# A change to a kernel

A Trainium2 kernel in raw Bass. Each change is traced through the code before it is run; then its result is given, and at the end why.

## The inputs

From the reference program:

~~~python
D_MODEL = 1024
BATCH = 1
SEQ = 256
DEPTH = 2
MIX_WIDTH = D_MODEL
DN_HEAD_DIM = 128
DN_WIDTH = D_MODEL // 2
DN_HEADS = DN_WIDTH // DN_HEAD_DIM
SB_HEAD_DIM = 64
SB_WIDTH = MIX_WIDTH - DN_WIDTH
SB_HEADS = SB_WIDTH // SB_HEAD_DIM
CONV_K = 4
CHUNK = 64
SB_BLOCK = 128
D_FF = 2816
N_EXPERTS = 8
TOP_K = 2
D_FF_EXPERT = 3584
N_DENSE = (DEPTH + 1) // 2
N_MOE = DEPTH // 2
EPS = 1e-6
IN_SPLITS = (DN_WIDTH, DN_WIDTH, DN_WIDTH, DN_WIDTH, DN_HEADS, DN_HEADS, SB_WIDTH, SB_WIDTH, SB_WIDTH)
P_IN = sum(IN_SPLITS)
kernel_name = "hybrid_deltanet_stickbreaking_moe"
_drawn_inputs = setup_inputs
def setup_inputs(seed: int = 0) -> dict:
    key = jax.random.key(seed)
    ks = jax.random.split(key, 19)
    def normal(k, shape, scale):
        return jax.random.normal(k, shape, jnp.float32) * scale
    def gain(k, shape):
        return 1.0 + 0.05 * jax.random.normal(k, shape, jnp.float32)
    x = normal(ks[0], (BATCH, SEQ, D_MODEL), 1.0)
    norm_mix_pre = gain(ks[1], (DEPTH, D_MODEL))
    norm_mix_post = gain(ks[2], (DEPTH, D_MODEL))
    norm_ffn_pre = gain(ks[3], (DEPTH, D_MODEL))
    norm_ffn_post = gain(ks[4], (DEPTH, D_MODEL))
    w_in = normal(ks[5], (DEPTH, D_MODEL, P_IN), D_MODEL ** -0.5)
    conv_w = normal(ks[6], (DEPTH, CONV_K, 3 * DN_WIDTH), CONV_K ** -0.5)
    dn_a_log = jnp.log(jax.random.uniform(ks[7], (DEPTH, DN_HEADS), jnp.float32, 1.0, 16.0))
    dt = jnp.exp(jax.random.uniform(ks[8], (DEPTH, DN_HEADS), jnp.float32, math.log(1e-3), math.log(1e-1)))
    dn_dt_bias = dt + jnp.log(-jnp.expm1(-dt))
    dn_norm_w = gain(ks[9], (DEPTH, DN_HEAD_DIM))
    sb_norm_w = gain(ks[10], (DEPTH, SB_HEAD_DIM))
    w_out = normal(ks[11], (DEPTH, MIX_WIDTH, D_MODEL), MIX_WIDTH ** -0.5)
    ffn_w_gate = normal(ks[12], (N_DENSE, D_MODEL, D_FF), D_MODEL ** -0.5)
    ffn_w_up = normal(ks[13], (N_DENSE, D_MODEL, D_FF), D_MODEL ** -0.5)
    ffn_w_down = normal(ks[14], (N_DENSE, D_FF, D_MODEL), D_FF ** -0.5)
    router_w = normal(ks[15], (N_MOE, D_MODEL, N_EXPERTS), D_MODEL ** -0.5)
    moe_w_gate = normal(ks[16], (N_MOE, N_EXPERTS, D_MODEL, D_FF_EXPERT), D_MODEL ** -0.5)
    moe_w_up = normal(ks[17], (N_MOE, N_EXPERTS, D_MODEL, D_FF_EXPERT), D_MODEL ** -0.5)
    moe_w_down = normal(ks[18], (N_MOE, N_EXPERTS, D_FF_EXPERT, D_MODEL), D_FF_EXPERT ** -0.5)
    return {"x": x, "norm_mix_pre": norm_mix_pre, "norm_mix_post": norm_mix_post,
            "norm_ffn_pre": norm_ffn_pre, "norm_ffn_post": norm_ffn_post, "w_in": w_in,
            "conv_w": conv_w, "dn_a_log": dn_a_log, "dn_dt_bias": dn_dt_bias, "dn_norm_w": dn_norm_w,
            "sb_norm_w": sb_norm_w, "w_out": w_out, "ffn_w_gate": ffn_w_gate, "ffn_w_up": ffn_w_up,
            "ffn_w_down": ffn_w_down, "router_w": router_w, "moe_w_gate": moe_w_gate,
            "moe_w_up": moe_w_up, "moe_w_down": moe_w_down}
def setup_inputs(seed=0):
    import zlib
    import numpy as np
    out = dict(_drawn_inputs(seed))
    spreads = {}
    factors = {}
    for name, (base, spread) in spreads.items():
        noise = np.random.default_rng([zlib.crc32(name.encode()), seed]).standard_normal(out[name].shape)
        drawn = base * np.exp(spread * noise) if base else spread * noise
        out[name] = __import__('jax').numpy.asarray(drawn.astype(out[name].dtype))
    for name, factor in factors.items():
        out[name] = (out[name] * factor).astype(out[name].dtype)
    return out
~~~

## The kernel

This version passes the check below. Parts that the changes do not touch are left out, as marked.

~~~python
from contextlib import ExitStack
import numpy as np
import concourse.bass as bass
from concourse import mybir
F32 = mybir.dt.float32
BF16 = mybir.dt.bfloat16
I32 = mybir.dt.int32
ALU = mybir.AluOpType
ACT = mybir.ActivationFunctionType
AX_X = mybir.AxisListType.X
P = 128
D = 1024
KD = D // P
T = 256
# ... lines 15 to 17 left out
DN_W = DN_H * DN_D
# ... lines 19 to 32 left out
MOE_TILES = (8, 8, 8, 4)
MOE_CH = len(MOE_TILES)
MOE_AT = tuple(sum(MOE_TILES[:c]) for c in range(MOE_CH))
N_CHUNK = 8 * MOE_CH
assert sum(MOE_TILES) * P == FF_E
C_BA = 4 * DN_W
C_Q = C_BA + 2 * DN_H
IN_RANGES = (((C_BA, C_Q), (0, 640)), ((640, 1408),), ((1408, 2048),),
             ((C_Q, C_Q + 512),), ((C_Q + 512, C_Q + 1024),), ((C_Q + 1024, C_Q + 1536),))
IN_WIDTH = tuple(sum(b - a for a, b in r) for r in IN_RANGES)
N_IN = len(IN_RANGES)
N_MIX = N_IN + 2
FIRST_FFN = N_MIX
FIRST_MIX = (0, N_MIX + FFN_CH)
FIRST_MOE = 2 * N_MIX + FFN_CH
UNIT = 2048
N_OWN = NSLOT * SLOT // UNIT
N_UNIT = N_OWN + 4
def unit_queue():
    units = []
    for q in range(N_CHUNK + 1):
        e, c = divmod(q, MOE_CH)
        if q < N_CHUNK:
            units += [("g", e, c, j) for j in range(MOE_TILES[c] // 2)]
        if q:
            e1, c1 = divmod(q - 1, MOE_CH)
            units += [("d", e1, c1, j) for j in range(MOE_TILES[c1] // 2)]
        if q < N_CHUNK:
            units += [("u", e, c, j) for j in range(MOE_TILES[c] // 2)]
    return units
UNITS = {u: n for n, u in enumerate(unit_queue())}
LAST_UNIT = {}
for _u, _n in UNITS.items():
    LAST_UNIT[_u[:3]] = _n
ROUND_UNITS = len(UNITS)
assert ROUND_UNITS % N_UNIT == 0
N_STEPS = 25
ROUTE_GD = 15
LEVELS = 7
C_ID = 0
C_UINC = C_ID + P
C_TRI = C_UINC + P
C_SB = C_TRI + P
C_LVL = C_SB + 3 * P
C_IOTA = C_LVL + LEVELS * P
C_W8 = C_IOTA + SLOTS
C_ALL = C_W8 + N_EXP
CONV_K = 4
CONV_T = 3 * DN_W // P
CONV_ROWS = DEPTH * CONV_K * CONV_T
R_MIX, R_FFN, R_DN, R_SB = 0, DEPTH * KD, 2 * DEPTH * KD, 2 * DEPTH * KD + DEPTH
NORM_ROWS = 2 * DEPTH * KD + 2 * DEPTH
def proj_steps():
    s = [("ba", 0, 0, 0)]
    for m in range(CONV_T):
        s.append(("conv", m, 0, 8 + m * P) if m < 5 else ("conv", m, 1, (m - 5) * P) if m < 11 else ("conv", m, 2, 0))
    s += [("z", 0, 2, P), ("z", 1, 2, P)]
    for i in range(4):
        s += [("sq", i, 3, i * P), ("sk", i, 4, i * P)]
    s += [("sv", 0, 5, 0), ("sv", 1, 5, 0)]
    return s
STEPS = proj_steps()
S_Z, S_SB, S_FILL = 13, 15, 18
def step_bank(n):
    return 4 + n % 4 if n < S_FILL else 7
BANK_PREV = {n: max((m for m in range(n) if step_bank(m) == step_bank(n)), default=None) for n in range(N_STEPS)}
LAST_STEP = {max(n for n, s in enumerate(STEPS) if s[2] == c): c for c in range(N_IN)}
def build(nc, x_in, consts, norm_mix_pre, norm_mix_post, norm_ffn_pre, norm_ffn_post, w_in, conv_w,
          dn_a_log, dn_dt_bias, dn_norm_w, sb_norm_w, w_out, ffn_gate, ffn_up, ffn_down, router_w,
          moe_gate, moe_up, moe_down, out):
    with ExitStack() as ctx:
        def sb(name, cols, dt=F32):
            return ctx.enter_context(nc.sbuf_tensor(name, [P, cols], dt))
        def sem(name):
            return ctx.enter_context(nc.semaphore(name))
# ... lines 108 to 118 left out
        late = sb("late", (N_UNIT - N_OWN) * UNIT + 512)
# ... lines 120 to 139 left out
        assert late_at[0] == late.shape[1]
        small = sb("small", 416)
        rounds_i = sb("rounds_i", 1, I32)
        def v3(t, a, lo=0, n=None):
            n = n or t.shape[1] - lo
# ... lines 145 to 183 left out
            at[0] += n
            return small[:, at[0] - n:at[0]]
        ssx, rsx, ssum = cols(2 * TT), cols(TT), cols(TT)
        mhalf = cols(16)
        negA = cols(2 * DN_H)
        nsum, rn = cols(16), cols(16)
        ba = cols(16)
        aa, sabs, sln, spl, g_log = cols(8), cols(8), cols(8), cols(8), cols(8)
        eb, beta = cols(8), cols(8)
        gsum = cols(16)
        gdiff, egl, kcoef = cols(4), cols(4), cols(4)
        eg, scoef, coefq, br = cols(8), cols(4), cols(8), cols(8)
        dss, drs = cols(8), cols(8)
        sss, srs = cols(16), cols(16)
        lg, sel1, sel2, lg2, cand, sel, gate, rank = (cols(16) for _ in range(8))
        m1, m2, mx, ge, gd, g1, g2 = (cols(2) for _ in range(7))
        cmax, cgt, ctwo = cols(1), cols(1), cols(1)
        cur_rank, cur_gate = cols(2 * TT), cols(2 * TT)
        assert at[0] <= 416
        rk, rq = rn[:, 0:8], rn[:, 8:16]
        ffn_hid = v3(LT_sb, 4)
        ffn_sg = v3(AT_sb, 4)
        moe_y = h_sb
        moe_yv = v3(h_sb, TT)
        xgT = [v3(wpost, KD, 0, KD * SLOTS), v3(AT_sb, KD, TT * SLOTS, KD * SLOTS)]
        onehot = [v3(AT_sb[:, :].bitcast(BF16), TT, j * TT * SLOTS, TT * SLOTS) for j in range(2)]
        h_part = [v3(b[:, :].bitcast(BF16), TT) for b in (DR_sb, SR, XT_sb)]
        h_rest = v3(BM, TT)
        ident_bf = sbe[:, 0:P // 2].bitcast(BF16)
        onehotT = [X_sb[0:SLOTS, j * T:(j + 1) * T] for j in range(2)]
        moe_sg = v3(BM, 8, 0, 8 * SLOTS)
        moe_hid = v3(LT_sb, 8, 0, 8 * SLOTS)
        y_tok = BM[0:SLOTS, D:2 * D]
        yT = v3(hT_sb, KD, 0, KD * SLOTS)
        ring_landed = [sem(f"ring_landed{i}") for i in range(NSLOT)]
        ring_used = sem("ring_used")
        unit_landed = [sem(f"unit_landed{i}") for i in range(N_UNIT)]
        unit_used = sem("unit_used")
        x_landed = [sem(f"x_landed{t}") for t in range(TT)]
        consts_landed, rows_landed, heads_landed, router_landed = (
            sem(n) for n in ("consts_landed", "rows_landed", "heads_landed", "router_landed"))
        wpost_landed, wpostf_landed, out_landed = (sem(n) for n in ("wpost_landed", "wpostf_landed", "out_landed"))
        params_ps, params_ready, half_ready, expA, negA_ready = (
            sem(n) for n in ("params_ps", "params_ready", "half_ready", "expA", "negA_ready"))
        ss_ready, rstd_mean, rstd_ready, h_dve, h_act = (
            sem(n) for n in ("ss_ready", "rstd_mean", "rstd_ready", "h_dve", "h_act"))
        hT_ps, hT_dve, hT_act = (sem(n) for n in ("hT_ps", "hT_dve", "hT_act"))
        proj_done, conv_base, conv_taps, conv_silu, qk_squares, z_gate, ba_copied, sb_copied = (
            sem(n) for n in ("proj_done", "conv_base", "conv_taps", "conv_silu", "qk_squares", "z_gate",
                             "ba_copied", "sb_copied"))
        norms_ps, norms_sum, norms_ready, v_ps, kT_ps = (
            sem(n) for n in ("norms_ps", "norms_sum", "norms_ready", "v_ps", "kT_ps"))
        gate_in, gate_exp, gates_ready, gcum_ps, gcum_ready, gexp_ready, coef_ready, bv_ready, kend_ready = (
            sem(n) for n in ("gate_in", "gate_exp", "gates_ready", "gcum_ps", "gcum_ready", "gexp_ready",
                             "coef_ready", "bv_ready", "kend_ready"))
        diag_ready, bc_ps, decay_in, decay_exp, decay_ready, betadecay_ready, kk_ps, LT_ready, AT_ready = (
            sem(n) for n in ("diag_ready", "bc_ps", "decay_in", "decay_exp", "decay_ready",
                             "betadecay_ready", "kk_ps", "LT_ready", "AT_ready"))
        BT_ready, M1_ps, M1_ready, XM_ps, XTM_ps, X_ready, XT_ready = (
            sem(n) for n in ("BT_ready", "M1_ps", "M1_ready", "XM_ps", "XTM_ps", "X_ready", "XT_ready"))
        vnew_ps, vnew_ready, state_ps, state_ready, ks_ps, rhs1_ready, dno_ps = (
            sem(n) for n in ("vnew_ps", "vnew_ready", "state_ps", "state_ready", "ks_ps", "rhs1_ready", "dno_ps"))
        dn_out, dn_rstd_in, dn_rstd, mixed_dn = (sem(n) for n in ("dn_out", "dn_rstd_in", "dn_rstd", "mixed_dn"))
        sbz_ps, sbz_ready, sb_soft, sb_softplus, sb_keep, sbc_ps, sb_expo, sb_weight, sb_wmask, sbo_ps = (
            sem(n) for n in ("sbz_ps", "sbz_ready", "sb_soft", "sb_softplus", "sb_keep", "sbc_ps", "sb_expo",
                             "sb_weight", "sb_wmask", "sbo_ps"))
        sb_sq, sb_ss, sb_rstd_in, sb_rstd, mixed_sb = (
            sem(n) for n in ("sb_sq", "sb_ss", "sb_rstd_in", "sb_rstd", "mixed_sb"))
        mixT_ps, mixT_dve, mixT_act = (sem(n) for n in ("mixT_ps", "mixT_dve", "mixT_act"))
        out_t0, ffn_t0, ident_landed = (sem(n) for n in ("out_t0", "ffn_t0", "ident_landed"))
        ba_landed, q01_landed = (sem(n) for n in ("ba_landed", "q01_landed"))
        part_ready, rest_ready, ident_ready = (sem(n) for n in ("part_ready", "rest_ready", "ident_ready"))
        post_ss, post_mean, post_rstd, post_w, x_ready = (
            sem(n) for n in ("post_ss", "post_mean", "post_rstd", "post_w", "x_ready"))
        gu_ps, sg_ready, hid_ready, down_done = (sem(n) for n in ("gu_ps", "sg_ready", "hid_ready", "down_done"))
        router_ps, route_step, route_exp, sel_ready, rank_ps, rounds_ready, moe_zero = (
            sem(n) for n in ("router_ps", "route_step", "route_exp", "sel_ready", "rank_ps", "rounds_ready",
                             "moe_zero"))
        cur_ready, onehot_ready, gather_ps, xg_ready, ohT_ps, ohT_ready = (
            sem(n) for n in ("cur_ready", "onehot_ready", "gather_ps", "xg_ready", "ohT_ps", "ohT_ready"))
        msg_ready, mhid_ready, y_act, y_dve, scatter_ps = (
            sem(n) for n in ("msg_ready", "mhid_ready", "y_act", "y_dve", "scatter_ps"))
        yT_act, yT_dve, yT_ps = (sem(n) for n in ("yT_act", "yT_dve", "yT_ps"))
        moe_acc = [sem(f"moe_acc{t}") for t in range(TT)]
        def bcl(ap, n):
            return ap.unsqueeze(2).broadcast_to([ap.shape[0], ap.shape[1], n])
        def bcm(ap, n):
            return ap.unsqueeze(1).broadcast_to([ap.shape[0], n, ap.shape[1]])
# ... lines 272 to 281 left out
        def unit_of(n):
            i = n % N_UNIT
# ... lines 284 to 290 left out
        def gate_ks(c, j):
            nk = 2 * 8 // MOE_TILES[c]
            return range(j * nk, (j + 1) * nk)
# ... lines 294 to 302 left out
        def per_round(r, n, a_round):
            return r * a_round + n
# ... lines 305 to 322 left out
        def half(h):
            return slice(h * 512, (h + 1) * 512)
# ... lines 325 to 332 left out
        def _(sp_):
            for t in range(TT):
                sp_.dma_start(xv[:, t, :], x_in[0, t * P:(t + 1) * P, :]).then_inc(x_landed[t], 16)
            def free_slot(n):
                if n >= NSLOT:
                    sp_.wait_ge(ring_used, n - NSLOT + 1)
            def load_rest_of_parameters():
                sp_.dma_start(rows[0:CONV_ROWS, 0:P], conv_w.rearrange("l k (t p) -> (l k t) p", p=P))\
                   .then_inc(rows_landed, 16)
                sp_.dma_start(rows[R_DN:R_DN + 2, P:2 * P], dn_norm_w).then_inc(rows_landed, 16)
                sp_.dma_start(rows[R_SB:R_SB + 2, P:P + SB_D], sb_norm_w).then_inc(rows_landed, 16)
                sp_.dma_start(rows[R_SB:R_SB + 2, P + SB_D:2 * P], sb_norm_w).then_inc(rows_landed, 16)
                sp_.dma_start(cst[:, P:C_ALL], consts[:, P:C_ALL]).then_inc(consts_landed, 16)
            def load_rows(n, ranges, src):
                free_slot(n)
                dst = in_cols(n, sum(b - a for a, b in ranges))
                src = src.rearrange("(k p) c -> p k c", p=P)
                at = 0
                if n == 0:
                    (a, b), (c, d) = ranges
                    sp_.dma_start(dst[:, :, 0:b - a], src[:, :, a:b]).then_inc(ba_landed, 16)
                    sp_.dma_start(dst[:, :, 8:8 + 2 * P], src[:, :, c:c + 2 * P]).then_inc(q01_landed, 16)
                    load_rest_of_parameters()
                    for lo, hi in ((0, 3), (3, 6), (6, KD)):
                        sp_.dma_start(dst[:, lo:hi, 8 + 2 * P:], src[:, lo:hi, c + 2 * P:d])\
                           .then_inc(ring_landed[0], 16)
                    return
                for i, (a, b) in enumerate(ranges):
                    cuts = (0, KD) if i < len(ranges) - 1 else (0, 4, KD) if len(ranges) > 1 else (0, 3, 6, KD)
                    for lo, hi in zip(cuts, cuts[1:]):
                        sp_.dma_start(dst[:, lo:hi, at:at + b - a], src[:, lo:hi, a:b])\
                           .then_inc(ring_landed[n % NSLOT], 16)
                    at += b - a
            def load_mixer(L):
                for c in range(N_IN):
                    load_rows(FIRST_MIX[L] + c, IN_RANGES[c], w_in[L])
                for h in range(2):
                    load_rows(FIRST_MIX[L] + N_IN + h, ((h * 512, (h + 1) * 512),), w_out[L])
            def load_ffn(n, wg, wu, wd):
                g, u, d = gate_up_down(n)
                s = ring_landed[n % NSLOT]
                sp_.dma_start(g, wg.rearrange("(k p) f -> p k f", p=P)).then_inc(s, 16)
                sp_.dma_start(u, wu.rearrange("(k p) f -> p k f", p=P)).then_inc(s, 16)
                sp_.dma_start(d, wd.rearrange("(i p) d -> p i d", p=P)).then_inc(s, 16)
            load_mixer(0)
            for c in range(FFN_CH):
                free_slot(FIRST_FFN + c)
                f = slice(c * FC, (c + 1) * FC)
                load_ffn(FIRST_FFN + c, ffn_gate[0][:, f], ffn_up[0][:, f], ffn_down[0][f, :])
            load_mixer(1)
            def first_free(n):
                if n < 6:
                    sp_.wait_ge(ring_used, FIRST_MOE - NSLOT + 1 + n // 3)
                elif n == 6:
                    sp_.wait_ge(dno_ps, DEPTH)
                    sp_.wait_ge(sb_ss, DEPTH * TT)
                elif n >= 10:
                    sp_.wait_ge(ring_used, FIRST_MOE - 1 + (n - 10) // 3)
            def moe_loads(r, first):
                for (kind, e, c, j), n in UNITS.items():
                    if first and n < N_UNIT:
                        first_free(n)
                    else:
                        sp_.wait_ge(unit_used, per_round(r, n - N_UNIT + 1, ROUND_UNITS))
                    if kind == "d":
                        lo = (MOE_AT[c] + 2 * j) * P
                        dst = down_unit(n)
                        src = moe_down[0, e][lo:lo + 2 * P, :].rearrange("(i p) d -> p i d", p=P)
                    else:
                        f = slice(MOE_AT[c] * P, (MOE_AT[c] + MOE_TILES[c]) * P)
                        ks = gate_ks(c, j)
                        dst = gate_unit(n, c)
                        src = (moe_gate if kind == "g" else moe_up)[0, e][ks.start * P:ks.stop * P, f]\
                            .rearrange("(k p) f -> p k f", p=P)
                    sp_.dma_start(dst, src).then_inc(unit_landed[n % N_UNIT], 16)
            moe_loads(0, True)
            sp_.wait_ge(rounds_ready, 1)
            rounds = sp_.value_load(rounds_i[0:1, 0:1], min_val=1, max_val=3)
            with sp_.If(rounds > 1):
                with sp_.Fori(1, rounds) as r:
                    moe_loads(r, False)
            for t in range(TT):
                sp_.wait_ge(x_ready, 2 * (3 * TT + t + 1))
                sp_.dma_start(out[0].rearrange("(t p) d -> p t d", p=P)[:, t, :], xv[:, t, :]).then_inc(out_landed, 16)
            sp_.wait_ge(out_landed, 32)
        @block.tensor
        def _(pe):
            mm = nc.tensor.matmul
            pe.wait_ge(ident_landed, 16)
            def param_transposes():
                pe.wait_ge(rows_landed, 16 * 6)
                nc.tensor.transpose(bank(7)[:, 0:CONV_ROWS], rows[0:CONV_ROWS, 0:P],
                                    ident[0:CONV_ROWS, 0:CONV_ROWS])
                nc.tensor.transpose(bank(7)[:, CONV_ROWS:CONV_ROWS + NORM_ROWS], rows[0:NORM_ROWS, P:2 * P],
                                    ident[0:NORM_ROWS, 0:NORM_ROWS]).then_inc(params_ps, 1)
            def transpose_h(u, t):
                for k in range(KD):
                    if k % 4 == 0:
                        pe.wait_ge(h_act if k else h_dve, TT * u + t + 1)
                    ins = nc.tensor.transpose(bank(2 * t + k // 4)[:, (k % 4) * P:(k % 4 + 1) * P],
                                              hv[:, t, k * P:(k + 1) * P], ident)
                    if k % 4 == 3:
                        ins.then_inc(hT_ps, 1)
            def hT_wait(u, t, k):
                if k < 4:
                    pe.wait_ge(hT_dve, TT * u + t + 1)
                else:
                    pe.wait_ge(hT_act, 4 * (TT * u + t) + k - 3)
            def project(L, n, tiles=None, ks=range(KD)):
                kind, i, c, col = STEPS[n]
                if BANK_PREV[n] is not None and 0 in ks:
                    pe.wait_ge(*evac_sem(L, BANK_PREV[n]))
# ... lines 445 to 592 left out
            def out_part(L, ks, t, hf):
                w = in_cols(FIRST_MIX[L] + N_IN + hf, 512)
                for k in ks:
                    ins = mm(bank(4 + 2 * t + hf), mixT[:, k, t * P:(t + 1) * P], w[:, k, :],
# ... lines 597 to 696 left out
            def dense_ffn():
# ... lines 698 to 717 left out
                def down(mt):
# ... lines 719 to 721 left out
                    for t in range(TT):
                        for half in range(2):
                            ins = mm(bank(4 + 2 * t + half), ffn_hid[:, mt % 4, t * P:(t + 1) * P],
                                     d[:, i, half * 512:(half + 1) * 512], start=(mt == 0), stop=(mt == n_mt - 1))
                    ins.then_inc(ring_used if i else down_done, 1)
                def last_downs():
                    for t in range(TT):
                        for mt in range(n_mt - 4, n_mt):
# ... lines 730 to 732 left out
                            for half in range(2):
                                if t == 1 and mt == n_mt - 1 and half == 1:
                                    transpose_h(2, 0)
                                ins = mm(bank(4 + 2 * t + half), ffn_hid[:, mt % 4, t * P:(t + 1) * P],
                                         d[:, mt % 2, half * 512:(half + 1) * 512],
# ... lines 738 to 755 left out
            for t in range(TT):
                if t:
                    transpose_h(3, 1)
                for k in range(KD):
                    hT_wait(3, t, k)
                    ins = mm(bank(4)[:, t * 8:(t + 1) * 8], hT[:, k, t * P:(t + 1) * P], rw[:, k, :],
                             start=(k == 0), stop=(k == KD - 1))
            ins.then_inc(router_ps, 1)
            pe.wait_ge(sel_ready, 1)
            r5 = bank(5)
            mm(r5[:, 0:8], ustrict, sel[:, 0:8], start=True, stop=True)
            mm(r5[:, 8:16], ustrict, sel[:, 8:16], start=True, stop=False)
            mm(r5[:, 8:16], ones, sel[:, 0:8], start=False, stop=True)
            mm(r5[:, 16:24], ones, sel[:, 0:8], start=True, stop=False)
            mm(r5[:, 16:24], ones, sel[:, 8:16], start=False, stop=True).then_inc(rank_ps, 1)
            pe.wait_ge(rounds_ready, 1)
            rounds = pe.value_load(rounds_i[0:1, 0:1], min_val=1, max_val=3)
            def gather(r, e):
                j = e % 2
                pe.wait_ge(onehot_ready, per_round(r, TT * (e + 1), TT * N_EXP))
                if e >= 2:
                    pe.wait_ge(moe_acc[1], per_round(r, e - 1, N_EXP))
                elif e == 1:
                    pe.wait_ge(ohT_ready, per_round(r, 1, N_EXP))
                for k in range(KD):
                    for t in range(TT):
                        for n, part in enumerate(h_part):
                            ins = mm(bank(6 + k // 4)[:, (k % 4) * SLOTS:(k % 4 + 1) * SLOTS],
                                     part[:, t, k * P:(k + 1) * P], onehot[j][:, t, :],
                                     start=(t == 0 and n == 0), stop=(t == 1 and n == 2))
                    if k % 4 == 3:
                        ins.then_inc(gather_ps, 1)
            def onehot_transposes(r, e):
                pe.wait_ge(xg_ready, per_round(r, 2 * (e + 1), 2 * N_EXP))
                for t in range(TT):
                    ins = mm(bank(6)[0:SLOTS, t * P:(t + 1) * P], onehot[e % 2][:, t, :], ident_bf, start=True, stop=True)
                ins.then_inc(ohT_ps, 1)
            def landed(r, n):
                pe.wait_ge(unit_landed[n % N_UNIT], per_round(r, 16 * (n // N_UNIT + 1), 16 * ROUND_UNITS // N_UNIT))
            def m_in(r, kind, e, c):
                q = MOE_CH * e + c
                if kind == "g" and c == 0:
                    pe.wait_ge(xg_ready, per_round(r, 2 * (e + 1), 2 * N_EXP))
                if q:
                    pe.wait_ge(msg_ready if kind == "g" else mhid_ready, per_round(r, q, N_CHUNK))
                b = 0 if kind == "g" else 2
                for j in range(MOE_TILES[c] // 2):
                    n = UNITS[kind, e, c, j]
                    landed(r, n)
                    w = gate_unit(n, c)
                    for i, k in enumerate(gate_ks(c, j)):
                        for m in range(MOE_TILES[c]):
                            o = bank(b + m // 4)[:, m % 4 * SLOTS:(m % 4 + 1) * SLOTS]
                            for lo in (0, P // 2):
                                ins = mm(o[lo:lo + P // 2, :], w[:, i, m * P + lo:m * P + lo + P // 2],
                                         xgT[e % 2][:, k, :], start=(k == 0 and m % 4 == 0), stop=(k == KD - 1),
                                         skip_group_check=True)
                    ins.then_inc(unit_used, 1)
            def m_down(r, e, c):
                pe.wait_ge(mhid_ready, per_round(r, MOE_CH * e + c + 1, N_CHUNK))
                if e and c == 0:
                    pe.wait_ge(yT_act, per_round(r, e, N_EXP))
                    pe.wait_ge(yT_dve, per_round(r, e, N_EXP))
                for j in range(MOE_TILES[c] // 2):
                    n = UNITS["d", e, c, j]
                    landed(r, n)
                    d = down_unit(n)
                    for i in range(2):
                        first, last = c == 0 and j == 0 and i == 0, c == MOE_CH - 1 and j == MOE_TILES[c] // 2 - 1 and i == 1
                        for m in range(KD):
                            o = bank(4 + m // 4)[:, m % 4 * SLOTS:(m % 4 + 1) * SLOTS]
                            for lo in (0, P // 2):
                                ins = mm(o[lo:lo + P // 2, :], d[:, i, m * P + lo:m * P + lo + P // 2],
                                         moe_hid[:, 2 * j + i, :], start=(first and m % 4 == 0), stop=last,
                                         skip_group_check=True)
                    ins.then_inc(unit_used, 1)
            def y_transposes(r, e):
                pe.wait_ge(yT_act, per_round(r, e + 1, N_EXP))
                pe.wait_ge(yT_dve, per_round(r, e + 1, N_EXP))
                if e < N_EXP - 1:
                    pe.wait_ge(ohT_ready, per_round(r, e + 2, N_EXP))
                for m in range(KD):
                    ins = nc.tensor.transpose(bank(6 + m // 4)[0:SLOTS, m % 4 * P:(m % 4 + 1) * P], yT[:, m, :], ident)
                ins.then_inc(yT_ps, 1)
            def scatter(r, e, t):
                if t == 0:
                    pe.wait_ge(ohT_ready, per_round(r, e + 1, N_EXP))
                    pe.wait_ge(y_act, per_round(r, e + 1, N_EXP))
                    pe.wait_ge(y_dve, per_round(r, e + 1, N_EXP))
                elif e < N_EXP - 1:
                    pe.wait_ge(moe_acc[0], per_round(r, e + 1, N_EXP))
                for half in range(2):
                    ins = mm(bank(scatter_bank(e, t) + half), onehotT[e % 2][:, t * P:(t + 1) * P],
                             y_tok[:, half * 512:(half + 1) * 512], start=True, stop=True)
                ins.then_inc(scatter_ps, 1)
            pe.wait_ge(part_ready, 3 * TT)
            pe.wait_ge(ident_ready, 1)
            with pe.Fori(0, rounds) as r:
                gather(r, 0)
                for e in range(N_EXP):
                    m_in(r, "g", e, 0)
                    if e:
                        m_down(r, e - 1, MOE_CH - 1)
                    else:
# ... lines 860 to 884 left out
                for t in range(TT):
                    pe.wait_ge(moe_acc[t], per_round(r, N_EXP, N_EXP))
        @block.scalar
        def _(act):
# ... lines 889 to 895 left out
            def pre_squares(u, t):
                for hf in range(2):
                    if u == 0:
                        act.wait_ge(x_landed[t], 16)
                    else:
                        act.wait_ge(x_ready, 2 * (TT * (u - 1) + t) + hf + 1)
                    A(act_junk[t][:, half(hf)], xv[:, t, half(hf)], ACT.Square, scale=D ** -0.5,
                      accum_out=ssx[:, 2 * t + hf:2 * t + hf + 1]).then_inc(ss_ready, 1)
            def normalise(u, t):
                act.wait_ge(rstd_ready, TT * u + t + 1)
                A(hv[:, t, half(1)], xv[:, t, half(1)], ACT.Copy, scale=rsx[:, t:t + 1]).then_inc(h_act, 1)
# ... lines 907 to 913 left out
            def post_squares(u, wait, src, t):
                wait(act, t)
                for hf in range(2):
                    if hf and u < 3:
                        act.wait_ge(post_w, 2 * (TT * u + t) + 1)
                    A(act_junk[t][:, half(hf)], src(t, hf), ACT.Square, scale=D ** -0.5,
                      accum_out=ssx[:, 2 * t + hf:2 * t + hf + 1]).then_inc(post_ss, 1)
# ... lines 921 to 926 left out
            def bank_half(t, hf):
                return bank(4 + 2 * t + hf)
            def conv_dst(m):
                return (qk[:, m, 1, :] if m < 4 else qk[:, m - 4, 0, :] if m < 8 else vT[:, m - 8, :])
            def mixer(L):
# ... lines 932 to 976 left out
                def sb_copy(n):
                    kind, i = STEPS[n][0], STEPS[n][1]
                    act.wait_ge(*step_sem(L, n))
                    if kind == "sv":
                        dst, src = hv[:, i, DN_W:D], bank(step_bank(n))
                    else:
                        dst, src = (sq_v if kind == "sq" else sk_v)[:, i, :], bank(step_bank(n))[:, 0:T]
                    A(dst, src, ACT.Copy).then_inc(sb_copied, 1)
# ... lines 985 to 1061 left out
            def onehotT_copy(r, e):
                act.wait_ge(ohT_ps, per_round(r, e + 1, N_EXP))
                A(onehotT[e % 2], bank(6)[0:SLOTS, 0:T], ACT.Copy).then_inc(ohT_ready, 1)
            def yT_copy(r, e):
                act.wait_ge(unit_used, per_round(r, LAST_UNIT["d", e, MOE_CH - 1] + 1, ROUND_UNITS))
                A(yT[:, 0:4, :], bank(4)[:, 0:4 * SLOTS].rearrange("p (a b) -> p a b", a=4), ACT.Copy).then_inc(yT_act, 1)
            def y_copy(r, e):
                act.wait_ge(yT_ps, per_round(r, e + 1, N_EXP))
                A(y_tok[:, 0:512], bank(6)[0:SLOTS, :], ACT.Copy).then_inc(y_act, 1)
            def m_silu(r, e, c):
                q = MOE_CH * e + c
                act.wait_ge(unit_used, per_round(r, LAST_UNIT["g", e, c] + 1, ROUND_UNITS))
                if q:
                    act.wait_ge(mhid_ready, per_round(r, q, N_CHUNK))
# ... lines 1076 to 1091 left out
            for t in range(TT):
                post_squares(3, lambda eng, t: eng.wait_ge(moe_acc[t], rounds * N_EXP),
                             lambda t, hf: moe_yv[:, t, half(hf)], t)
        @block.vector
        def _(dve):
            V = nc.vector
            def normalise(u, t):
                dve.wait_ge(rstd_ready, TT * u + t + 1)
                V.tensor_scalar(hv[:, t, half(0)], xv[:, t, half(0)], rsx[:, t:t + 1], None, ALU.mult)\
# ... lines 1101 to 1105 left out
            def post_weight(u, through, source, w, t):
                through(dve, t)
                for n, hf in enumerate((1, 0)):
                    if n and u < 3:
                        dve.wait_ge(post_ss, 2 * (TT * u + t) + 1)
                    V.tensor_tensor(post_tmp[t][:, half(hf)], source(t, hf), w[:, half(hf)], ALU.mult)\
                        .then_inc(post_w, 1)
            def residual(u, t):
                dve.wait_ge(post_rstd, TT * u + t + 1)
                dve.wait_ge(post_w, 2 * (TT * u + t + 1))
                for hf in range(2):
                    V.scalar_tensor_tensor(xv[:, t, half(hf)], post_tmp[t][:, half(hf)], rsx[:, t:t + 1],
                                           xv[:, t, half(hf)], ALU.mult, ALU.add).then_inc(x_ready, 1)
# ... lines 1119 to 1124 left out
            def bank_half(t, hf):
                return bank(4 + 2 * t + hf)
            def conv_dst(m):
                return (qk[:, m, 1, :] if m < 4 else qk[:, m - 4, 0, :] if m < 8 else vT[:, m - 8, :])
            def mixer(L):
# ... lines 1130 to 1140 left out
                def taps(m):
                    dve.wait_ge(conv_base, CONV_T * L + m + 1)
                    for n, i in enumerate((2, 1, 0)):
# ... lines 1144 to 1147 left out
                        V.scalar_tensor_tensor(conv_dst(m)[:, s:T], bank(step_bank(m + 1))[:, 0:T - s],
                                               prm[:, w:w + 1], conv_dst(m)[:, s:T], ALU.mult, ALU.add)\
# ... lines 1150 to 1156 left out
                V.tensor_tensor(aa.rearrange("p (t c) -> p t c", t=TT), a_v, bcm(dtb, TT), ALU.add)\
# ... lines 1158 to 1160 left out
                V.scalar_tensor_tensor(spl, aa, 0.0, sabs, ALU.max, ALU.add).then_inc(gates_ready, 1)
                V.tensor_scalar(eb, eb, 1.0, None, ALU.add).then_inc(gates_ready, 1)
# ... lines 1163 to 1181 left out
                V.tensor_scalar(nsum, bank(2)[:, 0:16], EPS, None, ALU.add).then_inc(norms_sum, 1)
# ... lines 1183 to 1214 left out
                def sb_plus(h):
# ... lines 1216 to 1219 left out
                    V.scalar_tensor_tensor(sp[:, h % 2, :], zm[:, h % 2, :], 0.0, sbe[:, :], ALU.max, ALU.add)\
# ... lines 1221 to 1234 left out
                def inverse_first(g):
                    s = slice(4 * g, 4 * g + 4)
# ... lines 1237 to 1240 left out
                def inverse_left(l, g):
                    s = slice(4 * g, 4 * g + 4)
# ... lines 1243 to 1246 left out
                def inverse_copy(l, g):
                    s = slice(4 * g, 4 * g + 4)
                    dve.wait_ge(XTM_ps, 2 * (6 * L + l - 1) + g + 1)
                    V.tensor_copy(XT[:, s, :], bank(4 + g).rearrange("p (a b) -> p a b", a=4)).then_inc(XT_ready, 1)
                def inverse_last(g):
                    s, hb = slice(4 * g, 4 * g + 4), P // 2
# ... lines 1253 to 1280 left out
                V.tensor_tensor(RH1, RH1, bv[:, 4:8, :], ALU.add).then_inc(rhs1_ready, 1)
                def head_sums(t):
                    dve.wait_ge(sb_sq, 2 * L + t + 1)
                    V.tensor_reduce(sss[:, 8 * t:8 * t + 8], v3((sbz, sbp)[t], SB_H, 0, 512), AX_X, ALU.add)\
# ... lines 1285 to 1302 left out
                V.tensor_tensor(o1, o1, bank(2).rearrange("p (a b) -> p a b", a=4), ALU.add).then_inc(dn_out, 1)
# ... lines 1304 to 1308 left out
                V.tensor_reduce(dss, v3(AT_sb, NPR), AX_X, ALU.add).then_inc(dn_rstd_in, 1)
# ... lines 1310 to 1347 left out
            def first_max(src, best, chosen):
                step(V.tensor_reduce(best, tv(src), AX_X, ALU.max))
                step(V.tensor_tensor(tv(cand), tv(src), bcl(best, N_EXP), ALU.is_equal))
# ... lines 1351 to 1357 left out
            step(V.scalar_tensor_tensor(lg2, sel1, -3.0e38, lg, ALU.mult, ALU.add))
            step(V.tensor_reduce(m2, tv(lg2), AX_X, ALU.max))
            first_max(lg2, m2, sel2)
            V.tensor_tensor(sel, sel1, sel2, ALU.add).then_inc(sel_ready, 1)
# ... lines 1362 to 1365 left out
            step(V.tensor_scalar(g1, ge, 1.0, None, ALU.add))
# ... lines 1367 to 1370 left out
            step(V.tensor_tensor(gate, sel1, sel2, ALU.add))
            dve.wait_ge(rank_ps, 1)
            step(V.tensor_reduce(cmax, bank(5)[:, 16:24], AX_X, ALU.max),
                 V.scalar_tensor_tensor(rank, bank(5)[:, 0:16], 1000.0, sel, ALU.add, ALU.mult))
            step(V.tensor_scalar(cgt, cmax, float(ROUND_LIMITS[0]), None, ALU.is_gt),
                 V.tensor_scalar(ctwo, cmax, float(ROUND_LIMITS[1]), 1.0, ALU.is_gt, ALU.add),
                 V.tensor_scalar(rank, rank, -1000.0, None, ALU.add))
            V.tensor_tensor(rounds_i[:, :], cgt, ctwo, ALU.add).then_inc(rounds_ready, 1)
# ... lines 1379 to 1381 left out
            def choose(r, e):
# ... lines 1383 to 1386 left out
                dve.wait_ge(cur_ready, per_round(r, 2 * (e + 1), 2 * N_EXP))
# ... lines 1388 to 1390 left out
            def gathered(r, e):
                for b in range(2):
                    dve.wait_ge(gather_ps, per_round(r, 2 * e + b + 1, 2 * N_EXP))
# ... lines 1394 to 1396 left out
            def yT_copy(r, e):
                dve.wait_ge(unit_used, per_round(r, LAST_UNIT["d", e, MOE_CH - 1] + 1, ROUND_UNITS))
                V.tensor_copy(yT[:, 4:8, :], bank(5)[:, 0:4 * SLOTS].rearrange("p (a b) -> p a b", a=4)).then_inc(yT_dve, 1)
            def y_copy(r, e):
                dve.wait_ge(yT_ps, per_round(r, e + 1, N_EXP))
                V.tensor_copy(y_tok[:, 512:D], bank(7)[0:SLOTS, :]).then_inc(y_dve, 1)
            def accumulate(r, e):
# ... lines 1404 to 1406 left out
                for t in range(TT):
                    dve.wait_ge(scatter_ps, per_round(r, TT * e + t + 1, TT * N_EXP))
                    V.scalar_tensor_tensor(moe_yv[:, t, :], bank(scatter_bank(e, t), 2),
                                           cur_gate[:, j * TT + t:j * TT + t + 1], moe_yv[:, t, :],
                                           ALU.mult, ALU.add).then_inc(moe_acc[t], 1)
                for t in range(TT):
                    dve.wait_ge(moe_acc[t], per_round(r, e + 1, N_EXP))
            def m_hidden(r, e, c):
                q = MOE_CH * e + c
                dve.wait_ge(unit_used, per_round(r, LAST_UNIT["u", e, c] + 1, ROUND_UNITS))
                dve.wait_ge(msg_ready, per_round(r, q + 1, N_CHUNK))
                V.tensor_tensor(by_bank(moe_hid, c), by_bank(moe_sg, c), tiles_of(2, c), ALU.mult).then_inc(mhid_ready, 1)
            with dve.Fori(0, rounds) as r:
# ... lines 1420 to 1425 left out
                    if e:
                        y_copy(r, e - 1)
                        accumulate(r, e - 1)
                    if e < N_EXP - 1:
                        choose(r, e + 1)
                    m_hidden(r, e, 1)
                    if e < N_EXP - 1:
                        gathered(r, e + 1)
                    m_hidden(r, e, 2)
                    m_hidden(r, e, 3)
                yT_copy(r, N_EXP - 1)
                y_copy(r, N_EXP - 1)
                accumulate(r, N_EXP - 1)
                V.tensor_scalar(rank, rank, -float(SLOTS), None, ALU.add).then_inc(route_step, 1)
                dve.wait_ge(route_step, r + (n[0] + 1))
            dve.wait_ge(wpostf_landed, 32)
            for t in range(TT):
                post_weight(3, lambda eng, t: None, lambda t, hf: moe_yv[:, t, half(hf)], wpost_ffn, t)
                residual(3, t)
        @block.gpsimd
        def _(pool):
            G = nc.gpsimd
            pool.dma_start(headp[:, 0:8], dn_a_log.rearrange("l h -> (l h)").partition_broadcast(P))\
                .then_inc(heads_landed, 16)
            pool.dma_start(headp[:, 8:16], dn_dt_bias.rearrange("l h -> (l h)").partition_broadcast(P))\
                .then_inc(heads_landed, 16)
            G.memset(mhalf, -0.5).then_inc(half_ready, 1)
            pool.wait_ge(half_ready, 1)
            def rsqrt(dst, src, scale, mid, done, n_mid):
                G.tensor_scalar(src, src, scale, EPS, ALU.mult, ALU.add).then_inc(mid, 1)
                pool.wait_ge(mid, n_mid)
                G.tensor_tensor(dst, src, mhalf[:, 0:src.shape[1]], ALU.pow).then_inc(done, 1)
            def row_rstd(n, t, parts, mid, done):
                pool.wait_ge(parts, 2 * n - 1)
                G.tensor_scalar(ssum[:, t:t + 1], ssx[:, 2 * t:2 * t + 1], EPS, None, ALU.add).then_inc(mid, 1)
                pool.wait_ge(parts, 2 * n)
                pool.wait_ge(mid, 2 * n - 1)
                G.tensor_tensor(ssum[:, t:t + 1], ssum[:, t:t + 1], ssx[:, 2 * t + 1:2 * t + 2], ALU.add)\
                    .then_inc(mid, 1)
                pool.wait_ge(mid, 2 * n)
                G.tensor_tensor(rsx[:, t:t + 1], ssum[:, t:t + 1], mhalf[:, 0:1], ALU.pow).then_inc(done, 1)
            def pre_rstd(u, t):
                row_rstd(TT * u + t + 1, t, ss_ready, rstd_mean, rstd_ready)
            def post_rstd_of(u, t):
                row_rstd(TT * u + t + 1, t, post_ss, post_mean, post_rstd)
            def post_then_pre(u):
                for t in range(TT):
                    post_rstd_of(u, t)
                    pre_rstd(u + 1, t)
            def mixer(L):
                if L == 0:
                    for t in range(TT):
                        pre_rstd(0, t)
                    pool.dma_start(v3(routw, KD), router_w[0].rearrange("(k p) e -> p k e", p=P))\
                        .then_inc(router_landed, 16)
                pool.wait_ge(gcum_ready, L + 1)
                G.tensor_tensor(diag_g, bcm(ident, NPR), bcl(gsum[:, 0:8], P), ALU.mult).then_inc(diag_ready, 1)
                pool.wait_ge(decay_exp, L + 1)
                G.tensor_tensor(DR, DR, bcm(uinc, NPR), ALU.mult).then_inc(decay_ready, 1)
                for m in range(8):
                    pool.wait_ge(conv_silu, CONV_T * L + m + 1)
                    src = qk[:, m, 1, :] if m < 4 else qk[:, m - 4, 0, :]
                    if m == 0:
                        pool.wait_ge(params_ps, 1)
                    G.tensor_tensor(squares[:, m, :], src, src, ALU.mult).then_inc(qk_squares, 1)
                pool.wait_ge(norms_sum, L + 1)
                G.tensor_tensor(rn, nsum, mhalf, ALU.pow).then_inc(norms_ready, 1)
                pool.wait_ge(gates_ready, 5 * (L + 1))
                G.tensor_tensor(diag_b, bcm(ident, NPR), bcl(br, P), ALU.mult).then_inc(diag_ready, 1)
                pool.wait_ge(decay_ready, 2 * L + 1)
                pool.wait_ge(norms_ready, L + 1)
                G.tensor_tensor(DR, DR, bcl(rk, P), ALU.mult).then_inc(decay_ready, 1)
                def blocks(l, g):
                    s = slice(4 * g, 4 * g + 4)
                    pool.wait_ge(LT_ready, 2 * L + g + 1)
                    if l:
                        pool.wait_ge(M1_ps, 2 * (LEVELS * L + l - 1) + g + 1)
                        if l == 1:
                            pool.wait_ge(XT_ready, 2 * LEVELS * L + g + 1)
                    G.tensor_tensor(BT[:, s, :], LT[:, s, :], bcm(cst[:, C_LVL + l * P:C_LVL + (l + 1) * P], 4),
                                    ALU.mult).then_inc(BT_ready, 1)
                def sb_keep_mask(h):
                    pool.wait_ge(sb_softplus, SB_H * L + h + 1)
                    G.tensor_tensor(sp[:, h % 2, :], sp[:, h % 2, :], sbmask, ALU.mult).then_inc(sb_keep, 1)
                def sb_weight_mask(h):
                    pool.wait_ge(sb_weight, SB_H * L + h + 1)
                    G.tensor_tensor(wT(h), wT(h), sbmask, ALU.mult).then_inc(sb_wmask, 1)
# ... lines 1513 to 1533 left out
                G.tensor_scalar(dss, dss, 1.0 / DN_D, EPS, ALU.mult, ALU.add).then_inc(dn_rstd, 1)
                pool.wait_ge(dn_rstd, 2 * L + 1)
                G.tensor_tensor(drs, dss, mhalf[:, 0:8], ALU.pow).then_inc(dn_rstd, 1)
# ... lines 1537 to 1542 left out
            G.tensor_copy(ident_bf, ident).then_inc(ident_ready, 1)
            for n in range(2):
                for t in range(TT):
# ... lines 1546 to 1548 left out
                    G.tensor_tensor(h_rest[:, t, :], h_rest[:, t, :] if n else hv[:, t, :], h_part[n][:, t, :],
# ... lines 1550 to 1552 left out
            G.memset(moe_y[:, :], 0.0).then_inc(moe_zero, 1)
# ... lines 1554 to 1573 left out
def kernel(**inputs):
# ... lines 1575 to 1578 left out
    for name in _INS:
        a = np.ascontiguousarray(inputs[name])
        arrays[f"in_{name}"] = a
        args.append(nc.dram_tensor(f"in_{name}", a.shape, mybir.dt.from_np(a.dtype), kind="ExternalInput").ap())
# ... lines 1583 to 1588 left out
~~~

## The check

Each version is built for the chip and then run in the instruction-level simulator with its race detector on. The run must end, and the outputs must be finite and agree with the reference within bounds. A version can fail by a data race, a semaphore race, a deadlock, NaN or inf, wrong values, a read of memory that it has not written, or a refusal by the build. The simulator fills memory that was never written with NaN and refuses most reads of bytes that still belong to an earlier tile.

## Change 1, to the kernel above

~~~diff
--- before.py
+++ after.py
@@ -1459,11 +1459,9 @@
                 pool.wait_ge(parts, 2 * n - 1)
                 G.tensor_scalar(ssum[:, t:t + 1], ssx[:, 2 * t:2 * t + 1], EPS, None, ALU.add).then_inc(mid, 1)
                 pool.wait_ge(parts, 2 * n)
-                pool.wait_ge(mid, 2 * n - 1)
-                G.tensor_tensor(ssum[:, t:t + 1], ssum[:, t:t + 1], ssx[:, 2 * t + 1:2 * t + 2], ALU.add)\
-                    .then_inc(mid, 1)
-                pool.wait_ge(mid, 2 * n)
-                G.tensor_tensor(rsx[:, t:t + 1], ssum[:, t:t + 1], mhalf[:, 0:1], ALU.pow).then_inc(done, 1)
+                pool.wait_ge(mid, n)
+                G.tensor_scalar(rsx[:, t:t + 1], ssx[:, 2 * t + 1:2 * t + 2], ssum[:, t:t + 1], -0.5, ALU.add, ALU.pow)\
+                    .then_inc(done, 1)
             def pre_rstd(u, t):
                 row_rstd(TT * u + t + 1, t, ss_ready, rstd_mean, rstd_ready)
             def post_rstd_of(u, t):
~~~

### Trace

1. The diff has one hunk, inside `row_rstd`.
 - Removed: the wait `pool.wait_ge(mid, 2 * n - 1)`, the `tensor_tensor` add on `ssum`, the wait `pool.wait_ge(mid, 2 * n)`, and the `tensor_tensor` pow reading `mhalf[:, 0:1]`.
 - Added: `pool.wait_ge(mid, n)` and one `G.tensor_scalar` on GpSimd. It writes `rsx[:, t:t + 1]`, streams `ssx[:, 2 * t + 1:2 * t + 2]`, takes `ssum[:, t:t + 1]` as a pointer scalar, takes -0.5 as immediate, and increments `done`.
 - Semaphores touched: `rstd_mean` or `post_mean` as `mid`, and `rstd_ready` or `post_rstd` as `done`. Buffers: columns of `small`, with no new allocation.

2. Count of `mid`. One increment per call remains, on `G.tensor_scalar(ssum..., EPS, None, ALU.add).then_inc(mid, 1)`. For `rstd_mean`, `pre_rstd(0, 0)` has n = 1, so the value goes 0 to 1 and the wait is 1. `pre_rstd(0, 1)` has n = 2: value 2, wait 2. A middle trip is `pre_rstd(2, 0)`: n = 5, four earlier calls, value 5, wait 5. The last is `pre_rstd(3, 1)`: n = 8, value 8, wait 8. `post_mean` runs the same numbers, with u = 3, t = 1 giving 8. The old waits 2n-1 and 2n needed each n once and in order, so the left-out callers do not change this count.

3. Does some other engine still expect two increments per call? In the printed code `rstd_mean` and `post_mean` appear only where they are created and in `pre_rstd` and `post_rstd_of`. The consumers wait on `done`: `act.wait_ge(rstd_ready, TT * u + t + 1)`, `dve.wait_ge(rstd_ready, TT * u + t + 1)` and `dve.wait_ge(post_rstd, TT * u + t + 1)`. `done` still gets one increment per call, so those thresholds hold.

4. Can `mid >= n` be met before this call's `ssum` is written? Before the call the value is n-1, and the next call's increment is issued only after this wait. Only the current first instruction can supply the nth. Its increment is attached to the engine instruction, and by the Trainium skill's GPSIMD reference a write completes when its data has landed in SBUF. The pointer scalar is therefore fresh.

5. Is `ssx[:, 2t+1]` complete when read? `pool.wait_ge(parts, 2 * n)` stays ahead of the new instruction. ScalarE issues the two halves for each t in order, each with an attached increment. For n = 1 the wait is 2, for n = 5 it is 10, for n = 8 it is 16. The first operation's wait, 2n-1, still covers column 2t.

6. Overwrites of `ssum`. In `post_then_pre(u)`, `post_rstd_of(u, t)` reads `ssum[:, t]` in its last instruction and `pre_rstd(u + 1, t)` rewrites it next. Could that write pass the read? The rewrite waits `ss_ready`; its square waits `x_ready`, whose `residual` waits `post_rstd`, incremented by the reading instruction itself. From pre to post, the post squares follow the normalised activation through the sublayer, behind `rstd_ready`. The read is closed by that chain.

7. Overwrites of `ssx` and `rsx`. Column 2t+1 was formerly read by an instruction ahead of `done`; now the reader itself increments `done`. Column 2t is read by the first operation, and `mid >= n` puts that before `done`. The next writer in ScalarE is downstream of `done` as in step 6. The write to `rsx` keeps its place after `parts >= 2n`. For the change from pre to post within one u, `parts` is `post_ss`, whose squares consume results computed from both normalised halves. For post to pre, the squares wait on `x_ready` from the residual halves that read `rsx`: first half for 2n-1, second for 2n. Both `rsx` reads precede the rewrite.

8. Arithmetic. Old: ((ssx[2t] + EPS) + ssx[2t+1])^-0.5. New: (ssx[2t+1] + (ssx[2t] + EPS))^-0.5. The operand order is stream plus scalar, then result to the power -0.5, so base and exponent are not reversed. Both sums are fp32 and the add commutes. The base is a mean of squares plus 1e-6, hence positive, with no NaN from pow. An intermediate store to fp32 is dropped, which can matter by rounding at most.

9. Operand legality. All operands are fp32 [128, 1] columns of SBUF, none in PSUM, which GpSimd could not reach. The pointer scalar is [P, 1] and only one is given, so no dtype pair arises. Two-op `G.tensor_scalar` already occurs in `rsqrt` with immediates, a pointer scalar with `V.tensor_scalar`, and `ALU.pow` on GpSimd only with `tensor_tensor`. Is pow with an immediate inside a GpSimd `tensor_scalar` accepted? The Trainium skill does not say. No printed line refuses it, and this remains a residual doubt rather than a found fault.

10. Leftovers. `mhalf` is still written and still read by `rsqrt` and `norms_ready`; `half_ready` keeps its pair. No wait is left without an increment, so no hang follows.

11. No fault was found. The riskiest new access is the pointer read of `ssum[:, t:t + 1]` just after its write on the same engine, closed by `pool.wait_ge(mid, n)`. The remaining risk is acceptance of the fused add-pow form by the build. The forecast is a pass.

Verdict before the run: it passes the check (chance of passing: 90 in 100).

### Result

The version was refused by the build.

~~~text
AssertionError: tensor_scalar on nc.gpsimd: op0=add and op1=pow must each be one of bypass, add, subtract, mult, max, min, is_equal, is_gt, is_ge, is_le, is_lt, the Pool engine's TENSOR_SCALAR op set (neuron-cc: NCC_IXCG966 "Instruction engine check failed (Pool)"; a bit-vector op pair is a Vector-engine-only form there, NCC_IBIR766). not_equal and the bit-vector ops run on nc.vector.tensor_scalar; divide, pow, mod and abs_max on neither engine's tensor_scalar
  line 1538, in _: mixer(0)
  line 1476, in mixer: pre_rstd(0, t)
  line 1466, in pre_rstd: row_rstd(TT * u + t + 1, t, ss_ready, rstd_mean, rstd_ready)
  line 1463, in row_rstd: G.tensor_scalar(rsx[:, t:t + 1], ssx[:, 2 * t + 1:2 * t + 2], ssum[:, t:t + 1], -0.5, ALU.add, ALU.pow)\
~~~

## Trying a fix

The build refuses the fused `G.tensor_scalar` in `row_rstd`, reached first from `pre_rstd(0, t)`: op0=add is in the Pool set, but op1=pow is not. Change 1 set this off by moving the power from a `tensor_tensor` with `mhalf` into `tensor_scalar`; step 9 only doubted it. Moving that form to `nc.vector` would not help, since the message bars pow there too. The other printed Pool powers use `tensor_tensor`, so none shares the slip. A repair that still uses two Pool instructions with one `mid` increment per call must supply the power by `tensor_tensor`. Fusing the two adds does this: both are allowed, with column 2t+1 as pointer scalar and `EPS` as immediate. That instruction reads both halves, so `parts >= 2 * n` must precede it.

~~~diff
--- before.py
+++ after.py
@@ -1457,10 +1457,9 @@
                 G.tensor_tensor(dst, src, mhalf[:, 0:src.shape[1]], ALU.pow).then_inc(done, 1)
             def row_rstd(n, t, parts, mid, done):
-                pool.wait_ge(parts, 2 * n - 1)
-                G.tensor_scalar(ssum[:, t:t + 1], ssx[:, 2 * t:2 * t + 1], EPS, None, ALU.add).then_inc(mid, 1)
                 pool.wait_ge(parts, 2 * n)
+                G.tensor_scalar(ssum[:, t:t + 1], ssx[:, 2 * t:2 * t + 1], ssx[:, 2 * t + 1:2 * t + 2], EPS,
+                                ALU.add, ALU.add).then_inc(mid, 1)
                 pool.wait_ge(mid, n)
-                G.tensor_scalar(rsx[:, t:t + 1], ssx[:, 2 * t + 1:2 * t + 2], ssum[:, t:t + 1], -0.5, ALU.add, ALU.pow)\
-                    .then_inc(done, 1)
+                G.tensor_tensor(rsx[:, t:t + 1], ssum[:, t:t + 1], mhalf[:, 0:1], ALU.pow).then_inc(done, 1)
             def pre_rstd(u, t):
                 row_rstd(TT * u + t + 1, t, ss_ready, rstd_mean, rstd_ready)
~~~

Both ops of the `tensor_scalar` are now add, and the pow form is the one the passing kernel used. The counts stay: `mid` reaches n once per call, `done` once. Both `ssx` reads come before `mid >= n`, hence before `done`, so later overwrites stay closed. Adding `EPS` last changes rounding at most. The remaining risk is the pointer scalar on a Pool `tensor_scalar`, a form not printed in the passing kernel; it seems small. Chance of passing: 92 in 100.

The patched version passed the check.

The run confirms that the build accepts a Pool `tensor_scalar` with two adds and a pointer scalar, and that the counts and values pass; the patched version was not run on a chip. The patch cures the refusal and keeps two instructions per call. It gives up taking the power inside `tensor_scalar`, and the overlap of the first add with the second square. No other printed line needs mending.

## Why change 1 failed

The deciding rule is the one in the message: a Pool `tensor_scalar` takes only operations from a fixed set, and the power is outside it. Before the change the power went through `tensor_tensor` with `mhalf[:, 0:1]` as exponent, which is not under that rule. The assertion is raised while the program is being built, at the first call, so no semaphore value or data is involved.

On a chip. The build refuses this version, so no program exists and nothing reaches a chip.

The trace in hindsight. Step 9 reached the right question, whether pow is accepted inside a GpSimd `tensor_scalar`. It then kept the answer as a "residual doubt", because no printed line refused it, and step 11 forecast a pass. The absence of a printed refusal does not show that the op is legal in this instruction.

The printed kernel held a strong hint. `rsqrt` uses a two-op `G.tensor_scalar` for mult and add, then issues a separate `G.tensor_tensor(dst, src, mhalf[:, 0:src.shape[1]], ALU.pow)`. A 16-column buffer is filled by `G.memset(mhalf, -0.5)` so that pow can take a tensor exponent, and the same form computes `rn` and `drs`. A constant exponent would make that buffer needless if the immediate form were legal. This suggests the restriction but does not prove it.

Step 9 also noted that a pointer scalar was printed with `V.tensor_scalar`; the passing kernel prints none on GpSimd. The patched version uses one on GpSimd and passes, so of the two unprinted features the op was the fault and the pointer was not.

The semaphore counts in steps 2 to 5 recount correctly, but they could not bear on a refusal at build.

To carry over. When a change puts an ALU op into a `tensor_scalar`, alone or fused, check it against the set that this instruction allows on the engine that runs it. Pow accepted in `tensor_tensor` says nothing about pow in `tensor_scalar`, and an exponent buffer such as `mhalf` is a reason to ask.
